# A change to a kernel

A Trainium2 kernel in Tile. Each change is traced through the code before it is run; then its result is given, and at the end why.

## The inputs

From the reference program:

~~~python
D_MODEL = 1024
BATCH = 1
SEQ = 256
DEPTH = 2
D_MIX = D_MODEL
GROUP_DIM = 64
W_A = D_MIX // 4
W_SSD = D_MIX // 2
W_CONF = D_MIX - W_A - W_SSD
A_CONV = 3
SSD_HEAD_DIM = 64
SSD_HEADS = W_SSD // SSD_HEAD_DIM
SSD_GROUPS = 2
SSD_STATE = 128
SSD_CONV = 4
SSD_CHUNK = 128
SSD_XBC = W_SSD + 2 * SSD_GROUPS * SSD_STATE
CONF_KERNEL = 31
IN_COLS = 3 * W_A + W_SSD + SSD_XBC + SSD_HEADS + 2 * W_CONF
D_FF = ((8 * D_MODEL // 3 + 127) // 128) * 128
N_EXPERTS = 8
TOP_K = 2
D_FF_EXPERT = 7 * D_MODEL // 2
MOE_BLOCK = 128
N_DENSE = (DEPTH + 1) // 2
N_MOE = DEPTH // 2
EPS = 1e-5
_SPLITS = list(np.cumsum([W_A, W_A, W_A, W_SSD, SSD_XBC, SSD_HEADS])[:])
kernel_name = "hybrid_shortconv_ssd_conformer_moe"
_drawn_inputs = setup_inputs
def setup_inputs(seed: int = 0) -> dict:
    key = jax.random.key(seed)
    ks = jax.random.split(key, 32)
    f32 = jnp.float32
    def nrm(k, shape, scale):
        return jax.random.normal(k, shape, f32) * scale
    def gain(k, shape):
        return 1.0 + 0.02 * jax.random.normal(k, shape, f32)
    dt0 = jnp.exp(jax.random.uniform(ks[5], (DEPTH, SSD_HEADS), f32,
                                     math.log(1e-3), math.log(1e-1)))
    dt_bias = dt0 + jnp.log(-jnp.expm1(-dt0))
    a_log = jnp.log(jax.random.uniform(ks[6], (DEPTH, SSD_HEADS), f32, 1.0, 16.0))
    return {
        'x': jax.random.normal(ks[0], (BATCH, SEQ, D_MODEL), f32),
        'norm_mix': gain(ks[1], (DEPTH, D_MODEL)),
        'w_in': nrm(ks[2], (DEPTH, D_MODEL, IN_COLS), D_MODEL ** -0.5),
        'conv_a_w': nrm(ks[3], (DEPTH, A_CONV, W_A), A_CONV ** -0.5),
        'conv_ssd_w': nrm(ks[4], (DEPTH, SSD_CONV, SSD_XBC), SSD_CONV ** -0.5),
        'conv_ssd_b': nrm(ks[7], (DEPTH, SSD_XBC), 0.02),
        'dt_bias': dt_bias,
        'a_log': a_log,
        'd_skip': 1.0 + 0.1 * jax.random.normal(ks[8], (DEPTH, SSD_HEADS), f32),
        'ssd_norm_w': gain(ks[9], (DEPTH, W_SSD)),
        'conv_conf_w': nrm(ks[10], (DEPTH, CONF_KERNEL, W_CONF), CONF_KERNEL ** -0.5),
        'conv_conf_b': nrm(ks[11], (DEPTH, W_CONF), 0.02),
        'conf_ln_g': gain(ks[12], (DEPTH, W_CONF)),
        'conf_ln_b': nrm(ks[13], (DEPTH, W_CONF), 0.02),
        'w_out': nrm(ks[14], (DEPTH, D_MIX, D_MODEL), D_MIX ** -0.5),
        'norm_ffn': gain(ks[15], (DEPTH, D_MODEL)),
        'ffn_w_gate': nrm(ks[16], (N_DENSE, D_MODEL, D_FF), D_MODEL ** -0.5),
        'ffn_w_up': nrm(ks[17], (N_DENSE, D_MODEL, D_FF), D_MODEL ** -0.5),
        'ffn_w_down': nrm(ks[18], (N_DENSE, D_FF, D_MODEL), D_FF ** -0.5),
        'moe_router': nrm(ks[19], (N_MOE, D_MODEL, N_EXPERTS), D_MODEL ** -0.5),
        'moe_w_gate': nrm(ks[20], (N_MOE, N_EXPERTS, D_MODEL, D_FF_EXPERT), D_MODEL ** -0.5),
        'moe_w_up': nrm(ks[21], (N_MOE, N_EXPERTS, D_MODEL, D_FF_EXPERT), D_MODEL ** -0.5),
        'moe_w_down': nrm(ks[22], (N_MOE, N_EXPERTS, D_FF_EXPERT, D_MODEL), D_FF_EXPERT ** -0.5),
        'norm_final': gain(ks[23], (D_MODEL,)),
    }
def setup_inputs(seed=0):
    import zlib
    import numpy as np
    out = dict(_drawn_inputs(seed))
    spreads = {}
    factors = {'conf_ln_g': 15.69,
     'conf_ln_b': 7.622,
     'norm_final': 24.463,
     'ssd_norm_w': 3.727,
     'norm_ffn': 5.764}
    for name, (base, spread) in spreads.items():
        noise = np.random.default_rng([zlib.crc32(name.encode()), seed]).standard_normal(out[name].shape)
        drawn = base * np.exp(spread * noise) if base else spread * noise
        out[name] = __import__('jax').numpy.asarray(drawn.astype(out[name].dtype))
    for name, factor in factors.items():
        out[name] = (out[name] * factor).astype(out[name].dtype)
    return out
~~~

## The kernel

This version passes the check below. Parts that the changes do not touch are left out, as marked.

~~~python
from contextlib import ExitStack
import concourse.bass as bass
import concourse.tile as tile
from concourse import mybir
from concourse.bass import ds
from concourse._compat import with_exitstack
F32 = mybir.dt.float32
F32R = mybir.dt.float32r
I32 = mybir.dt.int32
AF = mybir.ActivationFunctionType
OP = mybir.AluOpType
AX = mybir.AxisListType
P = 128
T = 256
D = 1024
KD = D // P
DFF = 2816
E = 8
DFE = 3584
EPS = 1e-5
BIG = 1000
RING_A = 4
RING_B = 4
SPLIT = 4
TAP_OFF = -2000
TAPS = 20
MANUAL = {mybir.EngineType.SP}
# ... lines 28 to 34 left out
):
    nc = tc.nc
    ACT, DVE, PE, POOL = nc.scalar, nc.vector, nc.tensor, nc.gpsimd
    const = ctx.enter_context(tc.tile_pool(name="const", bufs=1))
    ring_a = ctx.enter_context(tc.tile_pool(name="ring_a", bufs=RING_A))
    split = ctx.enter_context(tc.tile_pool(name="split", bufs=SPLIT))
    big = ctx.enter_context(tc.tile_pool(name="big", bufs=1))
    psum = ctx.enter_context(tc.tile_pool(name="psum", bufs=1, space=bass.MemoryType.PSUM))
    t1 = ExitStack()
    work = t1.enter_context(tc.tile_pool(name="work", bufs=1))
    ctx.enter_context(tc.manual_schedule(engines=MANUAL))
    NB = {"A": 4, "B": 2, "C": 2}
    def bank(tag):
        return psum.tile([P, 512], F32, tag=tag, name=f"ps{tag}", bufs=NB[tag])
    units = []
    def cols_unit(w, c0, n):
        units.append(dict(src=w[:, c0:c0 + n].rearrange("(k p) n -> p k n", p=P), k=KD, n=n, kind="col"))
    def rows_unit(w, r0, kt, c0=0, n=D, kind="row"):
        units.append(dict(src=w[r0:r0 + kt * P, c0:c0 + n].rearrange("(k p) n -> p k n", p=P),
                          k=kt, n=n, kind=kind))
    WIN = [(2312, 512), (1792, 512), (256, 512), (1280, 512), (0, 256), (768, 512)]
    FCH = [(0, 2)] + [(f, 4) for f in range(2, DFF // P, 4)]
    def mixer_units(i):
        for c0, n in WIN:
            cols_unit(w_in[i], c0, n)
        for h in range(2):
            rows_unit(w_out[i], 512 * h, 4, kind="raw")
    mixer_units(0)
    U_FFN = len(units)
    FU = {}
    def gu_unit(f0):
        units.append(dict(src=[ffn_w_gate[0][:, f0 * P:f0 * P + 256].rearrange("(k p) n -> p k n", p=P),
                               ffn_w_up[0][:, f0 * P:f0 * P + 256].rearrange("(k p) n -> p k n", p=P)],
                          k=KD, n=512, kind="gu"))
    for c, (f0, nf) in enumerate(FCH):
        for f in range(0, nf, 2):
            FU["gu", c, f] = len(units)
            gu_unit(f0 + f)
        if c:
            FU["dn", c - 1] = len(units)
            rows_unit(ffn_w_down[0], FCH[c - 1][0] * P, FCH[c - 1][1])
    FU["dn", len(FCH) - 1] = len(units)
    rows_unit(ffn_w_down[0], FCH[-1][0] * P, FCH[-1][1])
    U_MIX1 = len(units)
    mixer_units(1)
    N_T1 = len(units)
    MU = {}
    KCH = DFE // 512
    for k in range(E * KCH):
        e, c = divmod(k, KCH)
        order = [("g", k), ("u", k), ("d", k - 1)]
        if k == E * KCH - 1:
            order = [("g", k), ("d", k - 1), ("u", k), ("d", k)]
        for nm, kk in order:
            if kk < 0:
                continue
            MU[nm, kk] = len(units)
            e, c = divmod(kk, KCH)
            if nm == "d":
                rows_unit(moe_w_down[0, e], c * 512, 4, kind="mov")
            else:
                rows_unit((moe_w_gate if nm == "g" else moe_w_up)[0, e], 0, KD, c * 512, 512, kind="mov")
    NU = len(units)
    pieces = []
    for u, d in enumerate(units):
        if d["kind"] == "col":
            sl = [(slice(0, d["k"]), slice(j * P, (j + 1) * P)) for j in range(d["n"] // P)]
        elif d["kind"] == "gu":
            sl = [(slice(0, d["k"]), slice((a * 2 + f) * P, (a * 2 + f + 1) * P)) for f in range(2) for a in range(2)]
        elif d["kind"] == "raw":
            sl = []
        elif d["kind"] == "row":
            w = min(D, 1024 // d["k"])
            sl = [(slice(0, d["k"]), slice(j * w, (j + 1) * w)) for j in range(d["n"] // w)]
        else:
            w = 1024 // d["n"]
            sl = [(slice(j * w, (j + 1) * w), slice(0, d["n"])) for j in range(d["k"] // w)]
        d["p0"] = len(pieces)
        d["np"] = len(sl)
        pieces += [(u, a, b) for a, b in sl]
    FINE = {0} | set(range(NU - 6, NU))
    class Stream:
        def __init__(self):
            self.loaded = 0
            self.made = 0
            self.limit = RING_A
            self.freed = 0
            self.ring_b = None
            self.b_open = 0
            self.hl = {}
            self.raw = {}
            self.cap = None
        def place(self, u):
            if self.ring_b is None or u < self.b_open:
                return ring_a, "raw_a"
            r = (u - self.b_open) % (RING_A + RING_B)
            return (self.ring_b, "raw_b") if r < RING_B else (ring_a, "raw_a")
        def load_upto(self, n):
            n = min(n, NU)
            while self.loaded < n:
# ... lines 135 to 137 left out
                t = pool.tile([P, d["k"], d["n"]], F32, tag=tag, name="raw")
                if d["kind"] == "gu":
                    for n, s in enumerate(d["src"]):
                        nc.sync.dma_start(t[:, :, n * 256:(n + 1) * 256], s)
                elif u in FINE:
                    for _, a, b in pieces[d["p0"]:d["p0"] + d["np"]]:
                        nc.sync.dma_start(t[:, a, b], d["src"][:, a, b])
                else:
                    nc.sync.dma_start(t, d["src"])
                self.raw[u] = t
                self.loaded += 1
        def open_b(self, pool):
            self.ring_b = pool
            self.b_open = self.loaded
            self.limit = RING_A + RING_B
            self.load_upto(self.freed + self.limit)
        def direct(self, u):
            self.load_upto(u + 1)
            return self.raw[u]
        def done(self, u):
            self.raw.pop(u)
            while self.freed < self.loaded and self.freed not in self.raw:
                self.freed += 1
            self.load_upto(self.freed + self.limit)
        def make_upto(self, n):
            n = min(n, len(pieces) if self.cap is None else self.cap)
            while self.made < n:
                p = self.made
# ... lines 166 to 171 left out
                hi = split.tile(shp, F32R, tag="hi", name="whi")
                lo = split.tile(shp, F32R, tag="lo", name="wlo")
                ACT.copy(hi, raw)
                DVE.tensor_tensor(lo, raw, hi.bitcast(F32), op=OP.subtract)
                self.hl[p] = (hi, lo)
                self.made += 1
                if p + 1 == units[u]["p0"] + units[u]["np"]:
                    self.done(u)
        def get(self, u, j):
            p = units[u]["p0"] + j
            self.make_upto(p + SPLIT)
            assert self.made > p
            self.hl.pop(p - SPLIT, None)
            return self.hl[p]
    ws = Stream()
    ident = const.tile([P, P], F32, name="ident")
    mask3 = work.tile([P, 3, P], F32, name="mask3")
    upper = mask3[:, 0]
    strict = const.tile([P, P], F32, name="strict")
    ones = const.tile([P, P], F32, name="ones")
    before = const.tile([P, E, E], F32, name="before")
    jp = work.tile([P, P], F32, name="jp")
    POOL.iota(jp, pattern=[[1, P]], base=0, channel_multiplier=-1, allow_small_or_imprecise_dtypes=True)
    DVE.tensor_scalar(ident, jp, 0.0, None, op0=OP.is_equal)
    DVE.memset(ones, 1.0)
    for nm in ("rg", "rc"):
        work.tile([P, 4], F32, tag=nm, name=nm)
        work.tile([P, 4], F32, tag=nm + "v", name=nm + "v")
    work.tile([P, 512], F32, tag="rgb", name="rgb")
    work.tile([P, 4], F32, tag="rs_a4", name="rs_a4")
    work.tile([P, 4], I32, tag="rs_i4", name="rs_i4")
    warm = work.tile([P, 1], F32, name="warm")
    ACT.activation(warm, ones[:, 0:1], AF.Exp)
    xT = big.tile([P, KD, T], F32, tag="x0", name="xT")
    x_tok = big.tile([P, 2, D], F32, tag="x1", name="x_tok")
    nmix0 = work.tile([8, P], F32, name="nmix0")
# ... lines 208 to 211 left out
    POOL.iota(before, pattern=[[1, E], [-1, E]], base=0, channel_multiplier=0, allow_small_or_imprecise_dtypes=True)
    prow = [work.tile([P, P], F32, name=f"prow{i}") for i in range(2)]
    prow2 = work.tile([12, P], F32, name="prow2")
    COL = {}
    wdt = work.tile([P, 2, KD, 8], F32, name="wdt")
    wdh = work.tile([P, 2, KD, 8], F32R, name="wdh")
    wdl = work.tile([P, 2, KD, 8], F32R, name="wdl")
    dtb = work.tile([P, 2, 8], F32, name="dtb")
    alg = work.tile([P, 2, 8], F32, name="alg")
    dsk = work.tile([P, 2, 4], F32, name="dsk")
    wr = const.tile([P, KD, E], F32, name="wr")
    def bcast(ap, dims):
        return bass.AP(tensor=ap.tensor, offset=ap.offset, ap=[[0, P]] + dims)
    def prow_load(i):
        r = 0
        for nm, ap, n in (("conf", conv_conf_w[i].rearrange("k c -> (k c)"), 62),
                          ("conv_ssd", conv_ssd_w[i].rearrange("k c -> (k c)"), 32),
                          ("ssd_b", conv_ssd_b[i], 8), ("norm_mix", norm_mix[i], 8), ("norm_ffn", norm_ffn[i], 8),
                          ("conv_a", conv_a_w[i].rearrange("k c -> (k c)"), 6),
                          ("conf_b", conv_conf_b[i], 2), ("ln_g", conf_ln_g[i], 2)):
            (nc.gpsimd if i else nc.sync).dma_start(prow[i][r:r + n], ap.rearrange("(r c) -> r c", c=P))
            COL[nm] = r
            r += n
# ... lines 235 to 246 left out
    pc = [work.tile([P, P], F32, name=f"pc{i}") for i in range(2)]
    pc2 = work.tile([P, 12], F32, name="pc2")
    pcn = work.tile([P, 8], F32, name="pcn")
    def col(i, nm, j):
        if nm == "ln_b":
            return pc2[:, 2 * i + j:2 * i + j + 1]
        if nm == "ssd_norm":
            return pc2[:, 4 + 4 * i + j:5 + 4 * i + j]
        if nm == "norm_mix" and i == 0:
            return pcn[:, j:j + 1]
        return pc[i][:, COL[nm] + j:COL[nm] + j + 1]
    def tp(dst, src, n=P):
        PE.matmul(dst, lhsT=src, rhs=ident[:n, :n], start=True, stop=True, is_transpose=True)
    start = ctx.enter_context(ExitStack())
    start.enter_context(tc.manual_schedule(engines={mybir.EngineType.Activation, mybir.EngineType.DVE, mybir.EngineType.PE}))
    ps = bank("C")
    tp(ps[:, 0:8], nmix0, 8)
    DVE.tensor_copy(pcn, ps[:, 0:8])
    if True:
        for g in range(2):
            for t in range(2):
                ps = bank("A")
                for j in range(4):
                    tp(ps[:, j * P:(j + 1) * P], x_tok[:, t, (4 * g + j) * P:(4 * g + j + 1) * P])
                (DVE.tensor_copy if t else ACT.copy)(
                    xT[:, 4 * g:4 * g + 4, t * P:(t + 1) * P], ps.rearrange("p (j l) -> p j l", j=4))
    def load_cols(i):
        ps = bank("C")
        tp(ps[:, 0:P], prow[i])
        DVE.tensor_copy(pc[i], ps[:, 0:P])
        ACT.copy(wdh[:, i], wdt[:, i])
        DVE.tensor_tensor(wdl[:, i], wdt[:, i], wdh[:, i].bitcast(F32), op=OP.subtract)
    na = work.tile([P, 2, 8], F32, name="nega")
    def load_rest():
        ps = bank("C")
        PE.matmul(ps[:, 0:12], lhsT=prow2, rhs=ident[:12, :12], start=True, stop=True, is_transpose=True)
        DVE.tensor_copy(pc2, ps[:, 0:12])
        load_cols(1)
        DVE.tensor_tensor(wr, wr, pc[1][:, COL["norm_ffn"]:COL["norm_ffn"] + 8, None].to_broadcast([P, KD, E]),
                          op=OP.mult)
    small = [work]
    def sm(n, name, dt=F32):
        return small[0].tile([P, n], dt, tag=name, name=name, bufs=1)
    def rsqrt(y, v):
        n = v.shape[-1]
        yi = sm(n, f"rs_i{n}", I32)
        a = sm(n, f"rs_a{n}")
        DVE.tensor_scalar(yi, v.bitcast(I32), 1, None, op0=OP.arith_shift_right)
        DVE.tensor_scalar(yi, yi, -1, 0x5f3759df, op0=OP.mult, op1=OP.add)
        y0 = yi.bitcast(F32)
        for it in range(3):
            DVE.scalar_tensor_tensor(a, v, -0.5, y0, op0=OP.mult, op1=OP.mult)
            DVE.tensor_tensor(a, a, y0, op=OP.mult)
            DVE.scalar_tensor_tensor(y, a, 1.5, y0, op0=OP.add, op1=OP.mult)
            y0 = y
    def row_bcast(dst, src_cols):
        for t, c in enumerate(src_cols):
            tp(dst[:, t * P:(t + 1) * P], c.to_broadcast([P, P]))
    def mm3(ps, hi, lo, xh, xl, start, stop):
        kw = dict(skip_group_check=True)
        PE.matmul(ps, lhsT=hi, rhs=xh, start=start, stop=False, **kw)
        PE.matmul(ps, lhsT=hi, rhs=xl, start=False, stop=False, **kw)
        PE.matmul(ps, lhsT=lo, rhs=xh, start=False, stop=stop, **kw)
    def rb2(rb):
        return rb[:, None, :].to_broadcast([P, 2, T])
    def scaled_split(i, nm, j, xh, xl):
        w = col(i, nm, j)
        ACT.activation(xh[:, j], xT[:, j], AF.Copy, scale=w)
        DVE.scalar_tensor_tensor(xl[:, j], xT[:, j], w, xh[:, j].bitcast(F32), op0=OP.mult, op1=OP.subtract)
    def squares():
        sq = big.tile([P, KD, T], F32, tag="x1", name="sq")
        ACT.activation(sq, xT, AF.Square)
        for n in (4, 2, 1):
            DVE.tensor_tensor(sq[:, 0:n], sq[:, 0:n], sq[:, n:2 * n], op=OP.add)
        return sq[:, 0]
    def stage_in():
        return (big.tile([P, KD, T], F32R, tag="x2", name="xh"), big.tile([P, KD, T], F32R, tag="x3", name="xl"))
    def tok_sums(ps, src):
        for t in range(2):
            PE.matmul(ps[:, t:t + 1], lhsT=src[:, t * P:(t + 1) * P], rhs=ones[:, 0:1], start=True, stop=True)
    def rstd_from(ps, n, scale, name):
        v = sm(n, name + "v")
        r = sm(n, name)
        DVE.tensor_scalar(v, ps, scale, EPS, op0=OP.mult, op1=OP.add)
        rsqrt(r, v)
        return r
    def rb_from(r, nt=2, name="rb"):
        ps = bank("C")
        row_bcast(ps, [r[:, t:t + 1] for t in range(nt)])
        rb = work.tile([P, 512 if name == "rgb" else T], F32, tag=name, name=name)[:, :nt * P]
        ACT.copy(rb, ps[:, :nt * P])
        return rb
    def proj_pair(u, j0, xh, xl, n=2, tag="B"):
        ps = bank(tag).rearrange("p (a l) -> p a l", a=2)
        for a in range(n):
            hi, lo = ws.get(u, j0 + a)
            for k in range(KD):
                mm3(ps[:, a], hi[:, k], lo[:, k], xh[:, k], xl[:, k],
                    start=(a == 0 and k == 0), stop=(k == KD - 1))
        return ps
    def mixer(i, u0, xh, xl, sqs):
        UG, UBC, UA, UX, UB, UZ, UO1, UO2 = range(u0, u0 + 8)
        ws.cap = units[UO2 + 1]["p0"]
        own = ExitStack()
        mix = own.enter_context(tc.tile_pool(name="mix", bufs=1, side="right", reuse_waits="tile"))
        def wk(shp, nm, bufs=1, dt=F32):
            return mix.tile(shp, dt, tag=nm, name=nm, bufs=bufs)
        def tmp():
            return work.tile([P, 2, T], F32, tag="tmp", name="tmp", bufs=2)
# ... lines 356 to 360 left out
        yf = [wk([P, 4, T], "yf"), big.tile([P, 4, T], F32, tag="x4", name="yf")]
# ... lines 362 to 373 left out
        def conv4(ps, n, c0):
            xp = xps[n % 2]
            DVE.tensor_tensor(xp[:, :, 3:], ps, rb2(rb), op=OP.mult)
            for a in range(2):
                c = c0 + a
                o = act[:, c]
                ACT.activation(o, xp[:, a, 0:T], AF.Identity, scale=col(i, "conv_ssd", c), bias=col(i, "ssd_b", c))
                for k in range(1, 4):
                    DVE.scalar_tensor_tensor(o, xp[:, a, k:k + T], col(i, "conv_ssd", 8 * k + c), o,
                                             op0=OP.mult, op1=OP.add)
                ACT.activation(o, o, AF.Silu)
# ... lines 385 to 391 left out
        DVE.tensor_tensor(val, ps_v, rb2(rb), op=OP.mult)
        gat = tmp()
        DVE.tensor_tensor(gat, ps_g, rb2(rb), op=OP.mult)
# ... lines 395 to 399 left out
        def taps(k0, k1):
            for k in range(k0, k1):
                for c in range(2):
                    w = col(i, "conf", 2 * k + c)
                    src = gp[:, c, k:k + T]
                    if k == 0:
                        DVE.tensor_scalar(conv[:, c], src, w, col(i, "conf_b", c), op0=OP.mult, op1=OP.add)
                    else:
                        DVE.scalar_tensor_tensor(conv[:, c], src, w, conv[:, c], op0=OP.mult, op1=OP.add)
        with tc.high_priority(offset=TAP_OFF):
            taps(0, TAPS)
        psd = bank("C")
        for k in range(KD):
            mm3(psd[0:8, 0:T], wdh[:, i, k], wdl[:, i, k], xh[:, k], xl[:, k], start=(k == 0), stop=(k == KD - 1))
        dT = sm(T, "dT")[0:8]
        ACT.copy(dT, psd[0:8, 0:T])
        psd = bank("C")
        for t in range(2):
            tp(psd[:, t * 8:t * 8 + 8], dT[:, t * P:(t + 1) * P], 8)
        v = sm(16, "dtv")
        for t in range(2):
            DVE.scalar_tensor_tensor(v[:, t * 8:t * 8 + 8], psd[:, t * 8:t * 8 + 8], r[:, t:t + 1], dtb[:, i],
                                     op0=OP.mult, op1=OP.add)
        av = sm(16, "dta")
        DVE.scalar_tensor_tensor(av, v, -1.0, v, op0=OP.mult, op1=OP.max)
        ex = sm(16, "dte")
        ACT.activation(ex, av, AF.Exp, scale=-1.0)
        z = sm(16, "dtz")
        DVE.tensor_scalar(z, ex, 2.0, None, op0=OP.add)
        DVE.reciprocal(z, z)
        DVE.tensor_tensor(z, z, ex, op=OP.mult)
        z2 = sm(16, "dtz2")
        DVE.tensor_tensor(z2, z, z, op=OP.mult)
# ... lines 433 to 436 left out
        DVE.scalar_tensor_tensor(pl, pl, 1.0, z, op0=OP.add, op1=OP.mult)
        DVE.tensor_scalar(v, v, 0.0, None, op0=OP.max)
        dt = sm(16, "dt")
        DVE.scalar_tensor_tensor(dt, pl, 2.0, v, op0=OP.mult, op1=OP.add)
# ... lines 441 to 445 left out
        psc = bank("C")
        PE.matmul(psc[:, 0:16], lhsT=upper, rhs=dta, start=True, stop=True)
        PE.matmul(psc[:, 16:24], lhsT=ones, rhs=dta[:, 0:8], start=True, stop=True)
        cum = sm(16, "cum")
        DVE.tensor_copy(cum, psc[:, 0:16])
# ... lines 451 to 455 left out
        for g in range(2):
            ps = bank("C")
            PE.matmul(ps[:, 0:256], lhsT=act[:, 4 + g, 0:P], rhs=act[:, 6 + g, :], start=True, stop=True)
            PE.matmul(ps[:, 256:384], lhsT=act[:, 4 + g, P:T], rhs=act[:, 6 + g, P:T], start=True, stop=True)
            m = wk([P, 3, P], "cbm", 2)
            DVE.tensor_tensor(m, ps[:, 0:384].rearrange("p (a l) -> p a l", a=3), mask3, op=OP.mult)
            cbm.append(m)
        if i == 0:
            load_rest()
        mt = {}
        def decay(h):
# ... lines 467 to 471 left out
            ex = wk([P, 3, P], "ex", 2)
            ACT.activation(ex[:, 0], ps[:, 0:P], AF.Relu, scale=-1.0, bias=cum[:, h:h + 1])
            ACT.activation(ex[:, 1], ps[:, P:T], AF.Relu, scale=-1.0, bias=gx[:, h:h + 1])
            ACT.activation(ex[:, 2], ps[:, P:T], AF.Relu, scale=-1.0, bias=cum[:, 8 + h:9 + h])
            ACT.activation(ex, ex, AF.Exp, scale=-1.0)
            m = wk([P, 3, P], "mt", 8)
            DVE.tensor_tensor(m, ex, cbm[h // 4], op=OP.mult)
            mt[h] = m.rearrange("p a l -> p (a l)")
        def y_pair(c2):
            ps = bank("C").rearrange("p (a l) -> p a l", a=2)
            for a in range(2):
                for h in (4 * c2 + 2 * a, 4 * c2 + 2 * a + 1):
                    q = (h % 2) * 64
                    PE.matmul(ps[q:q + 64, a, :], lhsT=xdt[:, 0, h], rhs=mt[h][:, 0:T],
                              start=True, stop=False, skip_group_check=True)
                    PE.matmul(ps[q:q + 64, a, P:T], lhsT=xdt[:, 1, h], rhs=mt[h][:, T:T + P],
                              start=False, stop=True, skip_group_check=True)
            for a in range(2):
                c = 2 * c2 + a
                DVE.scalar_tensor_tensor(ys[:, c], act[:, c], dsk[:, i, c:c + 1], ps[:, a], op0=OP.mult, op1=OP.add)
        def z_pair(c2):
            ps = proj_pair(UZ, 2 * c2, xh, xl)
            z2 = zs[:, 2 * c2:2 * c2 + 2]
            DVE.tensor_tensor(z2, ps, rb2(rb), op=OP.mult)
            ACT.activation(z2, z2, AF.Silu)
        def gate(c2):
            z2, y2 = zs[:, 2 * c2:2 * c2 + 2], ys[:, 2 * c2:2 * c2 + 2]
            DVE.tensor_tensor(y2, y2, z2, op=OP.mult)
            s2 = wk([P, 2, T], "s2")
            ACT.activation(s2, y2, AF.Square)
            DVE.tensor_tensor(sqy[:, c2], s2[:, 0], s2[:, 1], op=OP.add)
        for h in range(4):
            decay(h)
        rbq = work.tile([P, T], F32, name="rbq", tag="rbq")
        ACT.activation(rbq, rb, AF.Square)
        ac = tmp()
        DVE.tensor_tensor(ac, psa, rb2(rbq), op=OP.mult)
# ... lines 509 to 516 left out
        DVE.tensor_tensor(ya, ya, rb2(rb), op=OP.mult)
# ... lines 518 to 522 left out
        DVE.tensor_tensor(ya, ya, psb, op=OP.mult)
# ... lines 524 to 536 left out
        def wo(u, j, k0, n):
            raw = ws.direct(u)
            b = u - UO1
            for a in range(2):
                w = slice(j * 256 + a * P, j * 256 + (a + 1) * P)
                for k in range(k0, k0 + n):
                    PE.matmul(acc[j][:, a], lhsT=raw[:, k, w], rhs=yf[b][:, k],
                              start=(b + k == 0 and a == 0), stop=(b + k == 4), skip_group_check=True)
        wo(UO1, 0, 0, 2)
        pss = bank("C")
# ... lines 547 to 550 left out
        with tc.manual_schedule(engines={mybir.EngineType.DVE}):
# ... lines 552 to 559 left out
            if i == 0:
                ws.done(UO1)
            ps = bank("C")
            for c in range(2):
                PE.matmul(ps[:, 0:T], lhsT=ones, rhs=conv[:, c], start=(c == 0), stop=(c == 1))
            for c in range(2):
                DVE.scalar_tensor_tensor(conv[:, c], ps[:, 0:T], -1.0 / 256, conv[:, c], op0=OP.mult, op1=OP.add)
            s2 = wk([P, 2, T], "s2")
            ACT.activation(s2, conv, AF.Square)
            DVE.tensor_tensor(s2[:, 0], s2[:, 0], s2[:, 1], op=OP.add)
            ACT.activation(warm, s2[:, 1, 0:1], AF.Silu)
# ... lines 571 to 578 left out
            for c in range(2):
                DVE.scalar_tensor_tensor(conv[:, c], conv[:, c], col(i, "ln_g", c), rcb, op0=OP.mult, op1=OP.mult)
                ACT.activation(yf[1][:, 2 + c], conv[:, c], AF.Silu, bias=col(i, "ln_b", c))
            ws.cap = None
            ws.make_upto(units[UO2 + 1]["p0"] + SPLIT)
        own.close()
        def last(j):
            wo(UO2, j, 2, 2)
            if j == 3:
                ws.done(UO2)
        return acc, last
    def residual(acc, j):
        DVE.tensor_tensor(xT[:, j], xT[:, j], acc[j // 2][:, j % 2], op=OP.add)
    def ffn(xh, xl, sqs):
        ah, al, ps_of = {}, {}, {}
        NC = len(FCH)
        own = ExitStack()
        fpool = own.enter_context(tc.tile_pool(name="fpool", bufs=2, side="right", reuse_waits="tile"))
        def gu(c, f):
            ps = bank("B" if c else "A").rearrange("p (a l) -> p a l", a=2)
            for a in range(2):
                hi, lo = ws.get(FU["gu", c, f - f % 2], 2 * (f % 2) + a)
                for k in range(KD):
                    mm3(ps[:, a], hi[:, k], lo[:, k], xh[:, k], xl[:, k],
                        start=(a == 0 and k == 0), stop=(k == KD - 1))
            return ps
        def act(c, f, ps):
            g = work.tile([P, 2, T], F32, tag="tmp", name="g", bufs=2)
            DVE.tensor_tensor(g, ps, rb2(rb), op=OP.mult)
            ACT.activation(g[:, 0], g[:, 0], AF.Silu)
            DVE.tensor_tensor(g[:, 0], g[:, 0], g[:, 1], op=OP.mult)
            ACT.copy(ah[c][:, f], g[:, 0])
            DVE.tensor_tensor(al[c][:, f], g[:, 0], ah[c][:, f].bitcast(F32), op=OP.subtract)
        def down(c, j):
            nf = FCH[c][1]
            w = 1024 // nf
            if (j * 256) % w == 0:
                ps_of["dn"] = ws.get(FU["dn", c], j * 256 // w)
            hi, lo = ps_of["dn"]
            o = (j * 256) % w
            for a in range(2):
                q = slice(o + a * P, o + (a + 1) * P)
                for f in range(nf):
                    mm3(acc[j][:, a], hi[:, f, q], lo[:, f, q], ah[c][:, f], al[c][:, f],
                        start=(c == 0 and a == 0 and f == 0), stop=(c == NC - 1 and f == nf - 1))
        for c, (f0, nf) in enumerate(FCH):
            ah[c] = fpool.tile([P, 4, T], F32R, tag="ah", name="ah")
            al[c] = fpool.tile([P, 4, T], F32R, tag="al", name="al")
            for f in range(nf):
                ps = gu(c, f)
                if c == 0 and f == 0:
                    ps_of["first"] = ps
                    pss = bank("C")
                    tok_sums(pss, sqs)
                    r = rstd_from(pss[:, 0:2], 2, 1.0 / D, "rstd")
                    continue
                if c == 0 and f == 1:
                    rb = rb_from(r)
                    act(0, 0, ps_of["first"])
                act(c, f, ps)
            if c == 0:
                acc = [bank("A").rearrange("p (a l) -> p a l", a=2) for _ in range(4)]
            else:
                for j in range(4):
                    down(c - 1, j)
        def last(j):
            down(NC - 1, j)
            if j == 3:
                own.close()
        return acc, last
    xh, xl = stage_in()
    for j in range(KD):
        if j == 1:
            ws.make_upto(1)
            prow_load(0)
        scaled_split(0, "norm_mix", j, xh, xl)
# ... lines 655 to 658 left out
    DVE.tensor_scalar(strict, jp, 0.0, None, op0=OP.is_gt)
    DVE.tensor_scalar(before, before, 0.0, None, op0=OP.is_gt)
    sqs = squares()
    def close(acc, fn, i, nm):
        xh, xl = stage_in()
        for j in range(4):
            fn(j)
            for c in (2 * j, 2 * j + 1):
                residual(acc, c)
                scaled_split(i, nm, c, xh, xl)
        return xh, xl, squares()
# ... lines 670 to 673 left out
    moe = ctx.enter_context(tc.tile_pool(name="moe", bufs=2, reuse_waits="tile"))
    small[0] = moe
    rb_pool = ctx.enter_context(tc.tile_pool(name="ring_b", bufs=RING_B, side="right", reuse_waits="tile"))
    wffn = big.tile([P, D], F32, tag="x2", name="wffn")
    nc.gpsimd.dma_start(wffn, bass.AP(tensor=norm_ffn.tensor, offset=norm_ffn.offset + D, ap=[[0, P], [1, D]]))
    ws.open_b(rb_pool)
    ws.done(U_MIX1 + 6)
    xt = big.tile([P, 2, D], F32, tag="x1", name="xt")
    hn = big.tile([P, 2, D], F32, tag="x3", name="hn")
    lps = bank("C")
    tb = {}
    def route(c):
        for t in range(2):
            PE.matmul(lps[:, t * 8:t * 8 + 8], lhsT=xT[:, c, t * P:(t + 1) * P], rhs=wr[:, c],
                      start=(c == 0 and t == 0), stop=(c == KD - 1), skip_group_check=True)
        for t in range(2):
            if c % 4 == 0:
                tb[t] = bank("B")
            tp(tb[t][:, (c % 4) * P:(c % 4 + 1) * P], xT[:, c, t * P:(t + 1) * P])
        if c % 4 == 3:
            q = slice((c - 3) * P, (c + 1) * P)
            for t in range(2):
                ACT.copy(xt[:, t, q], tb[t])
                DVE.tensor_tensor(hn[:, t, q], tb[t], wffn[:, q], op=OP.mult)
    for j in range(4):
# ... lines 699 to 706 left out
    def sm2(name):
        return sm(16, name).rearrange("p (t e) -> p t e", t=2)
    lg = sm2("lg")
    DVE.tensor_copy(lg, lps[:, 0:16].rearrange("p (t e) -> p t e", t=2))
    gt = moe.tile([P, 512], F32, tag="hh", name="gt", bufs=1)[:, 0:128].rearrange("p (t a b) -> p t a b", t=2, a=8)
    eq = moe.tile([P, 512], F32, tag="hl", name="eq", bufs=1)[:, 0:128].rearrange("p (t a b) -> p t a b", t=2, a=8)
    other = lg[:, :, None, :].to_broadcast([P, 2, E, E])
    mine = lg[:, :, :, None].to_broadcast([P, 2, E, E])
    DVE.tensor_tensor(eq, other, mine, op=OP.is_equal)
    DVE.tensor_tensor(gt, other, mine, op=OP.is_gt)
    DVE.tensor_tensor(eq, eq, before[:, None].to_broadcast([P, 2, E, E]), op=OP.mult)
    DVE.tensor_tensor(gt, gt, eq, op=OP.add)
    rk = sm2("rk")
    DVE.tensor_reduce(rk, gt, op=OP.add, axis=AX.X)
    sel = sm2("sel")
    DVE.tensor_scalar(sel, rk, 1.0, None, op0=OP.is_le)
    pps = bank("C")
    PE.matmul(pps[:, 0:16], lhsT=strict, rhs=sel, start=True, stop=False, skip_group_check=True)
    PE.matmul(pps[:, 8:16], lhsT=ones, rhs=sel[:, 0], start=False, stop=True, skip_group_check=True)
    slot = moe.tile([P, 2, E], F32, name="slot", bufs=1)
    DVE.scalar_tensor_tensor(slot, sel, -float(BIG), pps[:, 0:16].rearrange("p (t e) -> p t e", t=2),
                             op0=OP.mult, op1=OP.add)
    io = [moe.tile([P, P], F32, name=f"io{n}", bufs=1) for n in range(2)]
    for n in range(2):
        POOL.iota(io[n], pattern=[[1, P]], base=n * P - BIG, channel_multiplier=0, allow_small_or_imprecise_dtypes=True)
    def onehot(scol, base):
        g = moe.tile([P, 2, P], F32, tag="G", name="G", bufs=1)
        for t in range(2):
            DVE.tensor_scalar(g[:, t], base, scol(t), None, op0=OP.is_equal)
        return g
    gr = moe.tile([P, 2, E, 2], F32, name="gr", bufs=1)
    cnt_i = moe.tile([P, 1], I32, name="cnt_i", bufs=1)
    def gates():
        ss = sm(2, "ss")
        for t in range(2):
            sq = big.tile([P, D], F32, tag="x2", name="sqt")
            ACT.activation(sq, xt[:, t], AF.Square, accum_out=ss[:, t:t + 1])
        r = rstd_from(ss, 2, 1.0 / D, "rstd")
        DVE.tensor_copy(gr[:, :, :, 1], r[:, :, None].to_broadcast([P, 2, E]))
# ... lines 746 to 754 left out
        DVE.tensor_tensor(dv, dv, r, op=OP.mult)
# ... lines 756 to 758 left out
        DVE.tensor_scalar(g1, g2, 1.0, None, op0=OP.add)
        DVE.reciprocal(g1, g1)
        DVE.tensor_tensor(g2, g2, g1, op=OP.mult)
        for n, g in enumerate((g1, g2)):
            DVE.tensor_tensor(m[n], m[n], g[:, :, None].to_broadcast([P, 2, E]), op=OP.mult)
        DVE.tensor_tensor(gr[:, :, :, 0], m[0], m[1], op=OP.add)
        ps = bank("C")
        PE.matmul(ps[:, 0:8], lhsT=ones, rhs=sel[:, 0], start=True, stop=False)
        PE.matmul(ps[:, 0:8], lhsT=ones, rhs=sel[:, 1], start=False, stop=True)
        cnt = sm(1, "cnt")
        DVE.tensor_reduce(cnt, ps[:, 0:8], op=OP.max, axis=AX.X)
        DVE.tensor_copy(cnt_i, cnt)
    def gather(scol, gcol, base):
        g = onehot(scol, base)
        st = {}
        def part(n):
            ps = bank("C").rearrange("p (j l) -> p j l", j=4)
            for j in range(4):
                c = 4 * n + j
                for t in range(2):
                    PE.matmul(ps[:, j], lhsT=hn[:, t, c * P:(c + 1) * P], rhs=g[:, t],
                              start=(j == 0 and t == 0), stop=(t == 1), skip_group_check=True)
            if n == 0:
                xe = big.tile([P, 2, KD, P], F32R, tag="x0", name="xe")
                st["xh"], st["xl"] = xe[:, 0], xe[:, 1]
            xh, xl = st["xh"], st["xl"]
            ACT.copy(xh[:, 4 * n:4 * n + 4], ps)
            DVE.tensor_tensor(xl[:, 4 * n:4 * n + 4], ps, xh[:, 4 * n:4 * n + 4].bitcast(F32), op=OP.subtract)
        def back():
            ps = bank("C")
            for t in range(2):
                tp(ps[:, t * P:(t + 1) * P], g[:, t])
            for t in range(2):
                PE.matmul(ps[:, T:T + 2], lhsT=g[:, t], rhs=gcol(t), start=(t == 0), stop=(t == 1))
            st["s"] = moe.tile([P, T], F32R, tag="S", name="S")
            ACT.copy(st["s"], ps[:, 0:T])
            gs = moe.tile([P, 2], F32, tag="gs", name="gs")
            DVE.tensor_copy(gs, ps[:, T:T + 2])
            st["g"], st["r"] = gs[:, 0:1], gs[:, 1:2]
        return st, part, back
    def mm_gu(st, piece):
        ps = bank("A")
        xh, xl = st["xh"], st["xl"]
        for k in range(KD):
            hi, lo = piece(k // 2)
            PE.matmul(ps, lhsT=xh[:, k], rhs=hi[:, k % 2], start=(k == 0), stop=False)
            PE.matmul(ps, lhsT=xh[:, k], rhs=lo[:, k % 2], start=False, stop=False)
            PE.matmul(ps, lhsT=xl[:, k], rhs=hi[:, k % 2], start=False, stop=(k == KD - 1))
        return ps
    sgpr = big.tile([P, 2, 512], F32, tag="x4", name="sgpr")
    def swi(st, psg, psu):
        sg, pr = sgpr[:, 0], sgpr[:, 1]
        ACT.activation(sg, psg, AF.Silu, scale=st["r"])
        DVE.scalar_tensor_tensor(pr, psu, st["r"], sg, op0=OP.mult, op1=OP.mult)
        return pr
    def turn(pr):
        ps = bank("C")
        for f in range(4):
            tp(ps[:, f * P:(f + 1) * P], pr[:, f * P:(f + 1) * P])
        hh = moe.tile([P, 512], F32R, tag="hh", name="hh", bufs=1)
        hl = moe.tile([P, 512], F32R, tag="hl", name="hl", bufs=1)
        ACT.copy(hh, ps)
        DVE.tensor_tensor(hl, ps, hh.bitcast(F32), op=OP.subtract)
        return hh, hl
    def mm_down(psd, hh, hl, piece, first, last):
        for f in range(4):
            hi, lo = piece(f)
            q = slice(f * P, (f + 1) * P)
            for v in range(2):
                for n, (a, b) in enumerate(((hh, hi), (hh, lo), (hl, hi))):
                    PE.matmul(psd[v], lhsT=a[:, q], rhs=b[:, 0, v * 512:(v + 1) * 512],
                              start=(first and f == 0 and n == 0), stop=(last and f == 3 and n == 2))
    def y_evac(st, psd):
        st["y"] = big.tile([P, 2, D], F32R, tag="x2", name="y")
        y = st["y"]
        for v in range(2):
            q = slice(v * 512, (v + 1) * 512)
            ACT.activation(y[:, 0, q], psd[v], AF.Copy, scale=st["g"])
            DVE.scalar_tensor_tensor(y[:, 1, q], psd[v], st["g"], y[:, 0, q].bitcast(F32),
                                     op0=OP.mult, op1=OP.subtract)
    def scatter(st, t, v):
        ps = bank("C")
        q = slice(v * 512, (v + 1) * 512)
        for i in range(2):
            PE.matmul(ps, lhsT=st["s"][:, t * P:(t + 1) * P], rhs=st["y"][:, i, q], start=(i == 0), stop=(i == 1))
        DVE.tensor_tensor(xt[:, t, q], xt[:, t, q], ps, op=OP.add)
    NCH = DFE // 512
    NK = E * NCH
    def next_gather(e):
        return gather(lambda t: slot[:, t, e:e + 1], lambda t: gr[:, t, e], io[0])
    def flush(pr, last, psd):
        st, lc, lk = last
        hh, hl = turn(pr)
        return lambda: mm_down(psd, hh, hl, lambda f: ws.get(MU["d", lk], f), lc == 0, lc == NCH - 1)
    cur, part, back = next_gather(0)
    part(0)
    part(1)
    psd = last = prev = pr = None
    for k in range(NK):
        e, c = divmod(k, NCH)
        psg = mm_gu(cur, lambda j: ws.get(MU["g", k], j))
        if k == 0:
            gates()
        if c == 0:
            back()
        if last is not None:
            if last[1] == 0:
                psd = [bank("B"), bank("B")]
            down = flush(pr, last, psd)
            if k == NK - 1:
                down()
        psu = mm_gu(cur, lambda j: ws.get(MU["u", k], j))
        nst = cur
        if c == NCH - 1 and e + 1 < E:
            nst, part, back = next_gather(e + 1)
            part(0)
            part(1)
        if last is not None and k < NK - 1:
            down()
        if last is not None and last[1] == NCH - 1:
            y_evac(last[0], psd)
            prev = last[0]
        pr = swi(cur, psg, psu)
        last = (cur, c, k)
        cur = nst
        if c == 1 and prev is not None:
            for t in range(2):
                for v in range(2):
                    scatter(prev, t, v)
            prev = None
    flush(pr, last, psd)()
    wfin = rb_pool.tile([P, D], F32, tag="raw_b", name="wfin")
    nc.sync.dma_start(wfin, bcast(norm_final, [[1, D]]))
    def final_norm(each):
        o = big.tile([P, 2, 2, 512], F32, tag="x0", name="o")
        ssq = sm(4, "ssq").rearrange("p (t v) -> p t v", t=2)
        rr = sm(2, "rr")
        for t in range(2):
            for v in range(2):
                each(t, v)
                ACT.activation(o[:, t, v], xt[:, t, v * 512:(v + 1) * 512], AF.Square, accum_out=ssq[:, t, v:v + 1])
        DVE.tensor_tensor(rr, ssq[:, :, 0], ssq[:, :, 1], op=OP.add)
        r = rstd_from(rr, 2, 1.0 / D, "rstd")
        for t in range(2):
            for v in range(2):
                q = slice(v * 512, (v + 1) * 512)
                DVE.scalar_tensor_tensor(o[:, t, v], xt[:, t, q], r[:, t:t + 1], wfin[:, q], op0=OP.mult, op1=OP.mult)
                nc.sync.dma_start(out[0, t * P:(t + 1) * P, q], o[:, t, v])
    y_evac(last[0], psd)
    final_norm(lambda t, v: scatter(last[0], t, v))
    rv = nc.values_load(cnt_i[0:1, 0:1], min_val=0, max_val=T,
                        skip_runtime_bounds_check_because="a count of 256 tokens")
    with tc.If(rv > P):
        with tc.For_i(0, E, 1) as e:
            sc = moe.tile([P, 2, 1], F32, tag="sc", name="sc", bufs=1)
            gc = moe.tile([P, 2, 2], F32, tag="gc", name="gc", bufs=1)
            for t in range(2):
                DVE.tensor_copy(sc[:, t], slot[:, t, ds(e, 1)])
                DVE.tensor_copy(gc[:, t], gr[:, t, ds(e, 1)].rearrange("p e n -> p (e n)"))
            st, part, back = gather(lambda t: sc[:, t], lambda t: gc[:, t], io[1])
            part(0)
            part(1)
            back()
            def load(src, k, n):
                raw = ring_a.tile([P, k, n], F32, tag="raw_a", name="raw")
                nc.sync.dma_start(raw, src)
                made = {}
                def piece(j):
                    if j not in made:
                        w = 1024 // n
                        hi = split.tile([P, w, n], F32R, tag="hi", name="whi")
                        lo = split.tile([P, w, n], F32R, tag="lo", name="wlo")
                        ACT.copy(hi, raw[:, j * w:(j + 1) * w])
                        DVE.tensor_tensor(lo, raw[:, j * w:(j + 1) * w], hi.bitcast(F32), op=OP.subtract)
                        made[j] = (hi, lo)
                    return made[j]
                return piece
            psd = None
            for c in range(NCH):
                q = slice(c * 512, (c + 1) * 512)
                wg = load(moe_w_gate[0, ds(e, 1), :, q].rearrange("e (k p) n -> p (e k) n", p=P), KD, 512)
                wu = load(moe_w_up[0, ds(e, 1), :, q].rearrange("e (k p) n -> p (e k) n", p=P), KD, 512)
                wd = load(moe_w_down[0, ds(e, 1), q, :].rearrange("e (k p) n -> p (e k) n", p=P), 4, D)
                psg = mm_gu(st, wg)
                psu = mm_gu(st, wu)
                hh, hl = turn(swi(st, psg, psu))
                if c == 0:
                    psd = [bank("B"), bank("B")]
                mm_down(psd, hh, hl, wd, c == 0, c == NCH - 1)
            y_evac(st, psd)
            for t in range(2):
                for v in range(2):
                    scatter(st, t, v)
        final_norm(lambda t, v: None)
_INS = ['x', 'norm_mix', 'w_in', 'conv_a_w', 'conv_ssd_w', 'conv_ssd_b', 'dt_bias', 'a_log', 'd_skip',
        'ssd_norm_w', 'conv_conf_w', 'conv_conf_b', 'conf_ln_g', 'conf_ln_b', 'w_out', 'norm_ffn',
        'ffn_w_gate', 'ffn_w_up', 'ffn_w_down', 'moe_router', 'moe_w_gate', 'moe_w_up', 'moe_w_down',
        'norm_final']
_OUTS = [((1, 256, 1024), 'float32')]
def kernel(**inputs):
# ... lines 959 to 962 left out
    from concourse.bass_utils import run_bass_kernel_spmd as _run
    nc = _bacc.Bacc("TRN2", target_bir_lowering=False, num_devices=1)
    arrays, args = {}, []
    for name in _INS:
        a = _np.ascontiguousarray(inputs[name])
        arrays[f"in_{name}_dram"] = a
        args.append(nc.dram_tensor(f"in_{name}_dram", a.shape, _mybir.dt.from_np(a.dtype), kind="ExternalInput").ap())
    for i, (shape, dtype) in enumerate(_OUTS):
        dt = _mybir.dt.from_np(_np.dtype(dtype))
        args.append(nc.dram_tensor(f"out_{i}_dram", shape, dt, kind="ExternalOutput").ap())
# ... lines 973 to 978 left out
~~~

## The check

Each version is built for the chip and then run in the instruction-level simulator with its race detector on. The run must end, and the outputs must be finite and agree with the reference within bounds. A version can fail by a data race, a semaphore race, a deadlock, NaN or inf, wrong values, a read of memory that it has not written, or a refusal by the build. The simulator fills memory that was never written with NaN and refuses most reads of bytes that still belong to an earlier tile. Tile gives a tile its slot at its first write; tiles of one tag take their slots in the order in which the code first writes them, while other ready work may be reordered; a deadlock over slots is found when the kernel is built.

## Change 1, to the kernel above

~~~diff
--- before.py
+++ after.py
@@ -84,7 +84,7 @@
         e, c = divmod(k, KCH)
         order = [("g", k), ("u", k), ("d", k - 1)]
         if k == E * KCH - 1:
-            order = [("g", k), ("d", k - 1), ("u", k), ("d", k)]
+            order.append(("d", k))
         for nm, kk in order:
             if kk < 0:
                 continue
@@ -820,18 +820,19 @@
         ACT.copy(hh, ps)
         DVE.tensor_tensor(hl, ps, hh.bitcast(F32), op=OP.subtract)
         return hh, hl
-    def mm_down(psd, hh, hl, piece, first, last):
-        for f in range(4):
+    def mm_down(psd, hh, hl, piece, first, last, fs=range(4)):
+        for f in fs:
             hi, lo = piece(f)
             q = slice(f * P, (f + 1) * P)
             for v in range(2):
                 for n, (a, b) in enumerate(((hh, hi), (hh, lo), (hl, hi))):
                     PE.matmul(psd[v], lhsT=a[:, q], rhs=b[:, 0, v * 512:(v + 1) * 512],
                               start=(first and f == 0 and n == 0), stop=(last and f == 3 and n == 2))
-    def y_evac(st, psd):
-        st["y"] = big.tile([P, 2, D], F32R, tag="x2", name="y")
+    def y_evac(st, psd, vs=(0, 1)):
+        if 0 in vs:
+            st["y"] = big.tile([P, 2, D], F32R, tag="x2", name="y")
         y = st["y"]
-        for v in range(2):
+        for v in vs:
             q = slice(v * 512, (v + 1) * 512)
             ACT.activation(y[:, 0, q], psd[v], AF.Copy, scale=st["g"])
             DVE.scalar_tensor_tensor(y[:, 1, q], psd[v], st["g"], y[:, 0, q].bitcast(F32),
@@ -849,7 +850,7 @@
     def flush(pr, last, psd):
         st, lc, lk = last
         hh, hl = turn(pr)
-        return lambda: mm_down(psd, hh, hl, lambda f: ws.get(MU["d", lk], f), lc == 0, lc == NCH - 1)
+        return lambda fs=range(4): mm_down(psd, hh, hl, lambda f: ws.get(MU["d", lk], f), lc == 0, lc == NCH - 1, fs)
     cur, part, back = next_gather(0)
     part(0)
     part(1)
@@ -865,8 +866,6 @@
             if last[1] == 0:
                 psd = [bank("B"), bank("B")]
             down = flush(pr, last, psd)
-            if k == NK - 1:
-                down()
         psu = mm_gu(cur, lambda j: ws.get(MU["u", k], j))
         nst = cur
         if c == NCH - 1 and e + 1 < E:
@@ -886,26 +885,47 @@
                 for v in range(2):
                     scatter(prev, t, v)
             prev = None
-    flush(pr, last, psd)()
+    st = last[0]
+    down(range(3))
+    hh, hl = turn(pr)
+    down(range(3, 4))
+    hl_d = [ws.get(MU["d", NK - 1], f) for f in range(4)]
+    def last_down(v):
+        for f, (hi, lo) in enumerate(hl_d):
+            for n, (a, b) in enumerate(((hh, hi), (hh, lo), (hl, hi))):
+                PE.matmul(psd[v], lhsT=a[:, f * P:(f + 1) * P], rhs=b[:, 0, v * 512:(v + 1) * 512],
+                          start=False, stop=(f == 3 and n == 2))
+        y_evac(st, psd, (v,))
     wfin = rb_pool.tile([P, D], F32, tag="raw_b", name="wfin")
     nc.sync.dma_start(wfin, bcast(norm_final, [[1, D]]))
     def final_norm(each):
         o = big.tile([P, 2, 2, 512], F32, tag="x0", name="o")
+        sq = big.tile([P, 2, 512], F32, tag="x4", name="sqo")
         ssq = sm(4, "ssq").rearrange("p (t v) -> p t v", t=2)
         rr = sm(2, "rr")
-        for t in range(2):
-            for v in range(2):
+        for v in range(2):
+            q = slice(v * 512, (v + 1) * 512)
+            for t in range(2):
                 each(t, v)
-                ACT.activation(o[:, t, v], xt[:, t, v * 512:(v + 1) * 512], AF.Square, accum_out=ssq[:, t, v:v + 1])
+                ACT.activation(sq[:, t], xt[:, t, q], AF.Square, accum_out=ssq[:, t, v:v + 1])
+            for t in range(2 - 2 * v):
+                DVE.tensor_tensor(o[:, t, v], xt[:, t, q], wfin[:, q], op=OP.mult)
         DVE.tensor_tensor(rr, ssq[:, :, 0], ssq[:, :, 1], op=OP.add)
         r = rstd_from(rr, 2, 1.0 / D, "rstd")
         for t in range(2):
             for v in range(2):
                 q = slice(v * 512, (v + 1) * 512)
-                DVE.scalar_tensor_tensor(o[:, t, v], xt[:, t, q], r[:, t:t + 1], wfin[:, q], op0=OP.mult, op1=OP.mult)
+                if v == 0:
+                    ACT.activation(o[:, t, v], o[:, t, v], AF.Copy, scale=r[:, t:t + 1])
+                else:
+                    DVE.scalar_tensor_tensor(o[:, t, v], xt[:, t, q], r[:, t:t + 1], wfin[:, q],
+                                             op0=OP.mult, op1=OP.mult)
                 nc.sync.dma_start(out[0, t * P:(t + 1) * P, q], o[:, t, v])
-    y_evac(last[0], psd)
-    final_norm(lambda t, v: scatter(last[0], t, v))
+    def last_half(t, v):
+        if t == 0:
+            last_down(v)
+        scatter(st, t, v)
+    final_norm(last_half)
     rv = nc.values_load(cnt_i[0:1, 0:1], min_val=0, max_val=T,
                         skip_runtime_bounds_check_because="a count of 256 tokens")
     with tc.If(rv > P):
~~~

### Trace

1. Hunks, in order.
 - Unit order for k=55: now g55, u55, d54, d55; touches `MU`, the `raw_a`/`raw_b` rings and the piece order.
 - `mm_down` gains `fs`: which f it contracts into `psd[v]` (tag B banks).
 - `y_evac` gains `vs`: the `y` tile (tag x2) is made when 0 is in `vs`.
 - `flush` returns a lambda taking `fs`.
 - The loop loses the early `down()` at k=NK-1.
 - After the loop: `down(range(3))`, `turn(pr)` (tags hh, hl, bank C), `down(range(3, 4))`, `hl_d` (split tags hi, lo), `last_down(v)`.
 - `final_norm`: new tile `sqo` [P,2,512], `big` tag x4; loops now v outer; `o` (tag x0) is prescaled by `wfin` for v=0.
 - `last_half` replaces the `y_evac` call and the scatter lambda.

2. Does the stream order still match consumption? NCH=3584/512=7, NK=56. At k=55 the code gets g55, then builds `down` without calling it, then gets u55. After the loop it gets d54 f=0..2, d54 f=3, and d55 f=0..3. The list is g55, u55, d54, d55. The two orders agree, so `assert self.made > p` holds and no piece has been popped early.

3. Are the split slots enough? Let p0 be the first piece of d54; a "mov" unit with n=1024 has w=1, so d54 is p0..p0+3 and d55 is p0+4..p0+7. `get` makes up to p+3. At f=2, p0+5 is made, into the slot of p0+1, whose matmuls are already in the code. At f=3, p0+6 is made into the slot of p0+2. The first `hl_d` get makes p0+7, into the slot of p0+3, read by `down(range(3, 4))`. The later gets find `made` at the end. Four live pieces fill SPLIT=4 slots exactly. Lines of `make_upto` and `load_upto` are left out; the printed counts close this.

4. Is `hh` lost? `turn(pr)` writes new `hh` and `hl` (bufs=1) while `down(range(3, 4))`, later in the code, still reads the old pair. The new tile gets its slot at its first write, so `ACT.copy(hh, ps)` has to wait for the f=3 matmuls. Those need the old hh and the pieces at p0+3, made before `turn`. On PE the new transposes come before them and need only `pr`, `ident` and a C bank. ACT waits for PE, and PE does not wait for that copy. There is no cycle, even with every engine in code order; the cost is a stall only.

5. Are the accumulation flags right? d54 has lc=5, so `first` and `last` are both False: it adds to psd[0] and psd[1]. `last_down(v)` uses `start=False` throughout and stops at f=3, n=2. The transposes of `turn` go to a C bank, and the Trainium skill's PSUM page limits a `first_mm` clear to the bank it writes, so psd's bits stay set. psd[0] and psd[1] are separate tiles of a full bank, so evacuating the first while PE fills the second does not meet in a bank. The arithmetic is that of `mm_down` with v moved outward.

6. `y_evac` and the closures: `last_half` runs (0,0), (1,0), (0,1), (1,1). At t=0 it calls `last_down(v)`, so v=0 makes `y` and writes its columns 0:512 before `scatter(st, 0, 0)` reads them; v=1 fills 512:1024 before it is read. `st` is rebound in the If only after these calls have been traced. This closes.

7. `o`: `range(2 - 2 * v)` gives t=0,1 for v=0 and nothing for v=1. So o[:,t,0] = xt·wfin, then scaled by r in place; o[:,t,1] is written whole by the fused DVE instruction. Each DMA source has been written. ACT takes a [P,1] scale, which is legal. `wfin` is loaded before it is read.

8. The x4 tag. Who owns it? `sgpr = big.tile([P, 2, 512], F32, tag="x4", name="sgpr")` is one tile made before the expert loop, and `big` has bufs=1. Size is no concern: `sqo` is 4 KiB, as is `sgpr`. Before the change nothing took x4 after `sgpr`; the squares went into `o`. Now the first `final_norm` writes `sq[:, t]` into a new x4 tile. Is `sgpr` finished by then?

9. Testing that: the expert loop's last use is `turn(pr)` of step 4, which precedes `final_norm`. But the overflow branch, `with tc.If(rv > P):`, runs `hh, hl = turn(swi(st, psg, psu))`, and `swi` uses `sg, pr = sgpr[:, 0], sgpr[:, 1]` on the same tile object. No new `sgpr` is made there. The branch is built whatever the inputs, so these accesses count among sgpr's accessors, and sgpr's release depends on them all.

10. Can the branch then run ahead of `sqo`? The slot wait says that `ACT.activation(sq[:, t], xt[:, t, q], ...)` in the first `final_norm` must follow the release of `sgpr`, hence the If. The If is scheduled as one unit. It holds `scatter(st, t, v)`, which does `DVE.tensor_tensor(xt[:, t, q], xt[:, t, q], ps, op=OP.add)`: a write of xt that must follow the first `final_norm`'s reads of xt, the squares among them. So the squares wait for the slot, the slot for the If, and the If for the squares. That is a cycle, unlike step 4, where the late reader could run without the new tile.

11. Does another slot break it? x4 has one buffer, and the If's own `final_norm` asks for x4 again, behind the first `sqo`. The If also reuses x0 for `xe`, which must wait for the first `o`, whose results need the ssq made by the same squares. That is a second path into the same cycle. No reordering removes either edge.

12. Weighing: the split counts, the bank flags, the hh reuse and the output columns all close. The x4 reuse does not: a tile still used in the branch must give its only slot to `sqo`, whose instruction has to precede that branch. This holds on every schedule, and would be met while slots are assigned at build, before any value is computed. A read of stale `sgpr` bytes would need the slot to be handed over first, which the pending accesses prevent. The forecast is a slot deadlock at the build.

Verdict before the run: it deadlocks (chance of passing: 5 in 100).

### Result

The version deadlocked.

~~~text
DeadlockException: Deadlock detected!
Tile sqo_13039 (needed by I-13061, InstActivation from kernel.py::910) is waiting for a slot of tag 'x4' of pool 'big' (bufs=1); all of that tag's slots are held by sgpr_4798.
If the tiles on a line above must be live at the same time, raise bufs= for their tag or give some of them another tag.
  line 993, in kernel: with _tile.TileContext(nc) as tc:
~~~

## Trying a fix

Steps 8 to 10 found it: `sqo_13039`, needed by the Square `I-13061`, waits for the one `x4` slot (bufs=1) held by `sgpr_4798`, which the If still uses. The squares need storage without a new slot; `sgpr` itself has the same shape and dtype.

~~~diff
--- before.py
+++ after.py
@@ -901,5 +901,5 @@
     def final_norm(each):
         o = big.tile([P, 2, 2, 512], F32, tag="x0", name="o")
-        sq = big.tile([P, 2, 512], F32, tag="x4", name="sqo")
+        sq = sgpr
         ssq = sm(4, "ssq").rearrange("p (t v) -> p t v", t=2)
         rr = sm(2, "rr")
~~~

Without a second x4 tile nothing waits for the release of `sgpr`. The squares follow the last `turn(pr)` reads by ordinary dependencies, and the branch writes `sg` and `pr` afresh before reading them. No space is added. The remaining risk is a fault hidden so far, in the late reads of the old `hh` or the split slots, though the message listed neither as stuck. Chance of passing: 88 in 100.

The patched version passed the check.

The run confirms that the second x4 tile was the fault, and that the late reads of the old `hh` and the split slots pass the check too; the patched version was not run on a chip. The patch cures the fault for the check. It gives up only separate storage for the squares, since the If already had to follow them through `xt`. A tag of its own for `sqo` would need 4 KiB more per partition.

## Why change 1 failed

The rule that decides is Tile's release step: a tile gives up its slot only after all its accessors, those inside a `tc.If` included. The message confirms the holder; that the branch is what keeps the release late is read from the code.

Before the change the squares went into `o`, so no tile took x4 after `sgpr`, and the branch could reuse that tile freely.

On a chip. The build stops while the instructions are being ordered, so no program exists and nothing reaches a chip.

The trace in hindsight. The forecast of the trace was right. Steps 8 to 10 decided it: one x4 slot, `sgpr` used again in the branch, and the branch's write of `xt` behind the squares.

Step 3 leaned on left-out lines of `make_upto` and `load_upto`. The patched version keeps the split order, the `hh` reuse and the flags, so its pass settles those doubts for the check.

To carry over. When a new tile needs the slot of an earlier tile of its tag, look for every later use of the old tile object, including inside a `tc.If` traced further down. If one of them must run after the new tile's first write, the slot can never be handed over.
